# A change to a kernel

A Trainium2 kernel in raw Bass. Each change is traced through the code before it is run; then its result is given, and at the end why.

## The inputs

From the reference program:

~~~python
D_MODEL = 2048
BATCH = 1
SEQ = 512
DEPTH = 1
DEC_BATCH = 8
DEC_SEQ = 8
PAST_LEN = 2048
PAGE_SIZE = 128
A_WINDOWS = (128, 512, 2048)
A_DILATIONS = (1, 4, 16)
A_GROUPS = 3
A_HEADS = 8
A_HEAD_DIM = 128
A_WIDTH = A_HEADS * A_HEAD_DIM
A_QBLOCK = 128
ATT_SCALE = A_HEAD_DIM ** -0.5
SSM_D_INNER = D_MODEL
SSM_HEAD_DIM = 64
SSM_HEADS = SSM_D_INNER // SSM_HEAD_DIM
SSM_GROUPS = 8
SSM_D_STATE = 128
SSM_CONV_W = 4
SSM_CHUNK = 128
SSM_CONV_DIM = SSM_D_INNER + 2 * SSM_GROUPS * SSM_D_STATE
QKV_WIDTH = A_GROUPS * A_WIDTH
IN_SPLITS = (QKV_WIDTH, QKV_WIDTH, QKV_WIDTH, A_WIDTH, SSM_D_INNER, SSM_CONV_DIM, SSM_HEADS, D_MODEL, D_MODEL)
IN_WIDTH = sum(IN_SPLITS)
NORM_EPS = 1e-6
kernel_name = "hybrid_dilated_attn_ssd_step"
_drawn_inputs = setup_inputs
def setup_inputs(seed: int = 0) -> dict:
    key = jax.random.key(seed)
    ks = jax.random.split(key, 24)
    f32 = jnp.float32
    def nrm(k, shape, s):
        return jax.random.normal(k, shape, f32) * s
    wb = [min(w, PAST_LEN) for w in A_WINDOWS]
    kv_shape = lambda n: (DEPTH, DEC_BATCH, n, 2, A_HEADS, A_HEAD_DIM)
    dt0 = jnp.exp(jax.random.uniform(ks[15], (DEPTH, SSM_HEADS), f32, np.log(1e-3), np.log(1e-1)))
    return {
        "x_prompt": nrm(ks[0], (BATCH, SEQ, D_MODEL), 1.0),
        "x_sample": nrm(ks[1], (DEC_BATCH, DEC_SEQ, D_MODEL), 1.0),
        "cache_a_w128": nrm(ks[2], kv_shape(wb[0]), 1.0),
        "cache_a_w512": nrm(ks[3], kv_shape(wb[1]), 1.0),
        "cache_a_w2048": nrm(ks[4], kv_shape(wb[2]), 1.0),
        "state_conv": nrm(ks[5], (DEPTH, DEC_BATCH, SSM_CONV_W - 1, SSM_CONV_DIM), 1.0),
        "state_ssm": nrm(ks[6], (DEPTH, DEC_BATCH, SSM_HEADS, SSM_HEAD_DIM, SSM_D_STATE), 0.1),
        "c_prompt": nrm(ks[7], (BATCH, D_MODEL), 1.0),
        "c_sample": nrm(ks[8], (DEC_BATCH, D_MODEL), 1.0),
        "w_ada": nrm(ks[9], (DEPTH, D_MODEL, 3 * D_MODEL), 0.2 * D_MODEL ** -0.5),
        "b_ada": nrm(ks[10], (DEPTH, 3 * D_MODEL), 0.01),
        "g_pre": 1.0 + nrm(ks[11], (DEPTH, D_MODEL), 0.05),
        "g_post": 1.0 + nrm(ks[12], (DEPTH, D_MODEL), 0.05),
        "w_in": nrm(ks[13], (DEPTH, D_MODEL, IN_WIDTH), D_MODEL ** -0.5),
        "conv_w": nrm(ks[14], (DEPTH, SSM_CONV_W, SSM_CONV_DIM), SSM_CONV_W ** -0.5),
        "conv_b": nrm(ks[16], (DEPTH, SSM_CONV_DIM), 0.01),
        "dt_bias": dt0 + jnp.log(-jnp.expm1(-dt0)),
        "a_log": jnp.log(jax.random.uniform(ks[17], (DEPTH, SSM_HEADS), f32, 1.0, 16.0)),
        "d_skip": 1.0 + nrm(ks[18], (DEPTH, SSM_HEADS), 0.05),
        "g_ssm": 1.0 + nrm(ks[19], (DEPTH, SSM_D_INNER), 0.05),
        "w_o_a": nrm(ks[20], (DEPTH, A_WIDTH, D_MODEL), A_WIDTH ** -0.5),
        "w_o_b": nrm(ks[21], (DEPTH, SSM_D_INNER, D_MODEL), SSM_D_INNER ** -0.5),
        "w_o": nrm(ks[22], (DEPTH, D_MODEL, D_MODEL), D_MODEL ** -0.5),
    }
def setup_inputs(seed=0):
    import zlib
    import numpy as np
    out = dict(_drawn_inputs(seed))
    spreads = {}
    factors = {'g_post': 8.0, 'conv_b': 3.402, 'd_skip': 8.0, 'g_ssm': 8.0, 'w_o_a': 4.46}
    for name, (base, spread) in spreads.items():
        noise = np.random.default_rng([zlib.crc32(name.encode()), seed]).standard_normal(out[name].shape)
        drawn = base * np.exp(spread * noise) if base else spread * noise
        out[name] = __import__('jax').numpy.asarray(drawn.astype(out[name].dtype))
    for name, factor in factors.items():
        out[name] = (out[name] * factor).astype(out[name].dtype)
    return out
~~~

## The kernel

This version passes the check below. Parts that the changes do not touch are left out, as marked.

~~~python
from contextlib import ExitStack
import concourse.bass as bass
from concourse import mybir
F32 = mybir.dt.float32
F32R = mybir.dt.float32r
ACT = mybir.ActivationFunctionType
ALU = mybir.AluOpType
AX = mybir.AxisListType.X
ds = bass.ds
P = 128
D = 2048
KT = D // P
SEQ = 512
NB = 8
NT = 8
SAMP = NB * NT
TOK = SEQ + SAMP
# ... lines 18 to 20 left out
E = 128
AW = H * E
# ... lines 23 to 28 left out
SH = 32
# ... lines 30 to 33 left out
HALF = TOK // 2
# ... lines 35 to 67 left out
class Mem:
    def __init__(self, nc, ctx):
        self.nc, self.ctx = nc, ctx
        self.sems = []
# ... lines 72 to 75 left out
    def sem(self, name):
# ... lines 77 to 79 left out
        self.sems.append(self.nc.alloc_semaphore(name=name))
# ... lines 81 to 88 left out
UNITS = ([("q", g, h) for g in (2, 1, 0) for h in range(H)]
# ... lines 90 to 100 left out
KINDS = [kind for kind, _, _ in UNITS]
# ... lines 102 to 112 left out
SLOT_OF = {entry: NADA + i if i else EARLY for i, entry in enumerate(STREAM)}
ENTRY = {s: entry for entry, s in SLOT_OF.items()}
ENTRY.update({s: ("a", n) for n, s in enumerate(ADA_SLOT)})
SLOT, BEFORE, LOADS = [], [], []
# ... lines 117 to 138 left out
def unit_cols(u):
# ... lines 140 to 148 left out
    if kind == "t":
        return COL_DT, SH
# ... lines 151 to 153 left out
STORED = [kind in "qkzrA" for kind in KINDS]
STORES = [[sum(1 for v in range(u + 1) if v % 2 == c and STORED[v]) for u in range(NU)] for c in range(2)]
EVACS = [sum(1 for v in range(u + 1) if KINDS[v] not in "ABO") for u in range(NU)]
HEAD_ROWS = [u for u, kind in enumerate(KINDS) if kind in "kv"]
LAST_ROWS = [u for u, kind in enumerate(KINDS) if kind in "qkv"]
HEAD_DMAS = [{"k": 1, "v": 2}.get(kind, 0) for kind in KINDS]
LAST_DMAS = [{"q": 1, "k": 2, "v": 2}.get(kind, 0) for kind in KINDS]
# ... lines 161 to 193 left out
def phase_all(nc, A, S):
    with ExitStack() as ctx:
        m = Mem(nc, ctx)
        ident, vec = m.sb("ident_sb", [P, P]), m.sb("vec", [P, 240])
        act = m.sb("act", [P, 2 * KT, TOK], F32R)
        raw = m.sb("w_raw", [P, 3, KT, P])
        wh = m.sb("w_hi", [P, 2, KT, P], F32R)
        wl = m.sb("w_lo", [P, 2, KT, P], F32R)
        ev = m.sb("ev", [P, 2, TOK])
# ... lines 203 to 205 left out
        side = m.sb("side", [P, 18432])
        acc = [m.ps(f"acc{i}", (P, 2, 512)) for i in range(2)]
# ... lines 208 to 210 left out
        yraw = side[:, 0:KA * TOK].rearrange("p (k t) -> p k t", t=TOK)
        rbs = side[:, KA * TOK:2 * KA * TOK].rearrange("p (k t) -> p k t", t=TOK)
        mix = side[:, 9216:18432].rearrange("p (k t) -> p k t", t=TOK)
# ... lines 214 to 222 left out
        def m_high(n):
            return m_tile(n)[:, 0:TOK]
        def m_low(n):
            return m_tile(n)[:, TOK + SAMP:2 * TOK]
        def m_sample(n):
            return m_tile(n)[:, SEQ:TOK + SAMP]
        def operand(u, k, sl):
            kind = KINDS[u]
            if kind == "A":
                return oH[:, k, sl], oL[:, k, sl]
            if kind == "B":
                return y_high(k)[:, sl], y_low(k)[:, sl]
            return hH[:, k, sl], hL[:, k, sl]
        def depth(u):
            return KA if KINDS[u] == "A" else KT
# ... lines 238 to 252 left out
        def slot(s):
            return fourth if SLOT[s] == 3 else raw[:, SLOT[s], :, :]
# ... lines 255 to 287 left out
        spare = raw[:, 2, :, :].rearrange("p k n -> p (k n)")
        St = side[:, 8448:8704]
        lastm = side[0:SAMP, 8704:8736].rearrange("p (h b) -> p h b", h=4)
        carry = side[:, 8744:8872]
        de42 = side[:, 8736:8744].rearrange("p (a h) -> p a h", a=2)
        ysq = side[:, 8928:10080].rearrange("p (j t) -> p j t", j=2)
        selr = side[0:27, 8928:9440]
        rst = side[:, 8928:9504]
# ... lines 296 to 302 stand in the diff
        extS = side[:, 17100:17276].rearrange("p (a b t) -> p a b t", a=2, b=NB)
        stc = side[:, 17276:17372].rearrange("p (q b k) -> p q b k", q=4, b=NB)
        dtt = side[:, 17372:17532].rearrange("p (c h) -> p c h", c=5)
        cst = side[:, 17532:17692].rearrange("p (c h) -> p c h", c=5)
        blockm = side[0:SAMP, 17692:17756]
        owner = side[0:SAMP, 17756:17764]
        dsk = side[:, 17764:17780]
        hv = side[0:SH, 17780:17784]
# ... lines 311 to 327 left out
        xT = ([raw[:, i, :, :].rearrange("p k n -> p (k n)") for i in range(3)]
# ... lines 329 to 332 left out
        o_banks = [ps_t[:, :], ps_w[:, :], Y, Z] + [acc[(O0 - 1) % 2][:, i, :] for i in range(2)]
        s_banks = [acc[O0 % 2][:, i, :] for i in range(2)]
        def o_bank(g, t):
            return o_banks[(4 * g + t) % 6] if t < 4 else s_banks[g % 2][0:SAMP, :]
        def sems(*names):
            return [m.sem(n) for n in names]
        c_in, v_in, x_in, const_in = sems("c_in", "v_in", "x_in", "const_in")
        w_in, ra_in = sems("w_in0", "w_in1", "w_in2", "w_in3"), sems("ra_in0", "ra_in1", "ra_in2")
        c_act, c_t, v_t, set_up, pool_set = sems("c_act", "c_t", "v_t", "set_up", "pool_set")
        part_c, part_t = sems("part_c", "part_t")
        ada_used, sq_done, root_done, rstd_done, x_scaled = sems("ada_used", "sq_done", "root_done", "rstd_done", "x_scaled")
        mod_done, h_t, h_m, h_f, a_in, a_hi, a_lo = *sems("mod_done", "h_t", "h_m", "h_f"), sems("a_in0", "a_in1", "a_in2", "a_in3"), *sems("a_hi", "a_lo")
        gate_d, gate_out = sems("gate_d", "gate_out")
        hi, lo, used, evac = sems("hi_done", "lo_done", "mm_done", "evac_done")
        stored = sems("stored0", "stored1")
        tok_t, tok_c, tok_out = sems("tok_t", "tok_c", "tok_out")
        smp_t, smp_c, smp_out = sems("smp_t", "smp_c", "smp_out")
        q_in, d_in, n_in, nq_in = sems("q_in0", "q_in1"), sems("d_in0", "d_in1"), *sems("n_in", "nq_in")
        d_mul, d_sum, n_mul, n_sum = sems("d_mul", "d_sum", "n_mul", "n_sum")
        sm_m, sm_x, sm_e, sm_w = sems("sm_m", "sm_x", "sm_e", "sm_w")
        o_add, fold_t, zd_in, os_g, os_out = sems("o_add", "fold_t", "zd_in", "os_g", "os_out")
        qk_in, va_in, za_in, oa_out = sems("qk_in", "va_in", "za_in", "oa_out")
# ... lines 355 to 361 stand in the diff
        cb_t, cb_m, md, cs, xe, yt, stt, yd, sd = sems("cb_t", "cb_m", "md", "cs", "xe", "yt", "stt", "yd", "sd")
        hT_in, h0_in = sems("hT_in0", "hT_in1", "hT_in2"), sems("h0_in0", "h0_in1")
        bm, sn_m, sn_t, sn_a, s_out = sems("bm", "sn_m", "sn_t", "sn_a", "s_out")
        st_t, st_c, p_out = sems("st_t", "st_c", "p_out")
        yz, ysq_d, ysum, ss_t, rt, yr, yn, y_out = sems("yz", "ysq_d", "ysum", "ss_t", "rt", "yr", "yn", "y_out")
        ma_d, mr_in, mr_d = m.sem("ma_d"), sems("mr_in0", "mr_in1"), m.sem("mr_d")
        rc = m.sem("rc")
        o_t, o_s, o_f, o_c, y_free, oa_free, fin_in, gg_d, f_sum, f_s, f_p, f_d, f_out = sems("o_t", "o_s", "o_f", "o_c", "y_free", "oa_free", "fin_in", "gg_d", "f_sum", "f_s", "f_p", "f_d", "f_out")
        block = ctx.enter_context(nc.Block())
        cache = [A["cache_a_w128"][0], A["cache_a_w512"][0], A["cache_a_w2048"][0]]
        newbuf = [A["s_kv128"][0], A["s_kv512"][0], A["s_kv2048"][0]]
        outp = [A["p_kv128"][0, 0], A["p_kv512"][0, 0], A["p_kv2048"][0, 0]]
        def step_of(half, offset):
            j = half - ATT0 - offset
            return (j // (4 * PACE), j % (4 * PACE) // PACE) if 0 <= j < 4 * H * PACE and j % PACE == 0 else None
        def after(eng, sem, n):
# ... lines 378 to 383 stand in the diff
                eng.wait_ge(mr_d, 2 * (u - B0) + 1)
            else:
                eng.wait_ge(evac, EVACS[u])
        @block.sync
        def _(sp):
            def slot_free(s):
# ... lines 390 to 393 left out
                if kind == "u":
                    sp.wait_ge(lo, 2 * n + 2)
                    if KINDS[n] == "A":
# ... lines 397 to 402 left out
            def weights(u):
                s, kind = SLOT_OF["u", u], KINDS[u]
                slot_free(s)
                slot, n = raw[:, SLOT[s], :, :].rearrange("p k n -> p (k n)"), UNITS[u][2]
                if kind == "t":
                    sp.dma_start(raw[:, SLOT[s], :, 0:SH], A["w_dt_t"].rearrange("p (k n) -> p k n", n=SH)).then_inc(w_in[SLOT[s]], 16)
                elif kind == "A":
                    sp.dma_start(slot[:, 0:KA * P], A["w_o_a_t"][n]).then_inc(w_in[SLOT[s]], 16)
                    sp.dma_start(slot[:, KA * P:KA * P + TOK], S["projT"][COL_R + n * P:COL_R + (n + 1) * P, :]).then_inc(ra_in[SLOT[s]], 16)
                elif kind in "BO":
                    sp.dma_start(slot, A["w_o_b_t" if kind == "B" else "w_o_t"][n]).then_inc(w_in[SLOT[s]], 16)
                else:
                    n = unit_cols(u)[0]
                    n = n // P if n < COL_DT else (n - SH) // P
                    sp.dma_start(slot, A["w_in_t"][n]).then_inc(w_in[SLOT[s]], 16)
# ... lines 418 to 426 left out
            for n in range(NADA):
# ... lines 428 to 432 left out
                sp.dma_start(slot(s).rearrange("p k n -> p (k n)"), A["w_ada_t"][(n % 2) * KT + n // 2]).then_inc(w_in[SLOT[s]], 16)
            sp.dma_start(causal[:, :], A["causal"]).then_inc(const_in, 16)
            def gate_weights(n):
                s = SLOT_OF["g", n]
                slot_free(s)
                sp.dma_start(raw[:, SLOT[s], :, :].rearrange("p k n -> p (k n)"), A["w_ada_t"][2 * KT + n]).then_inc(w_in[SLOT[s]], 16)
# ... lines 439 to 460 left out
            def decode_loads(half):
# ... lines 462 to 491 left out
                if half == NEWS0 + 2:
                    sp.wait_ge(n_mul, 2)
                    new_queries(0, 0)
                if half == NEWS0 + 5:
# ... lines 496 to 498 left out
                    sp.wait_ge(n_mul, 6)
# ... lines 500 to 504 left out
                if half == FOLD0 - 2:
                    sp.dma_start(zd.rearrange("p (h t) -> p h t", h=H),
                                 S["projT"][COL_ZA:COL_ZA + AW, SEQ:TOK].rearrange("(h e) t -> e h t", h=H)).then_inc(zd_in, 16)
                if half == FOLD0 + 2:
                    sp.wait_ge(os_g, 1)
                    sp.dma_start(S["oaT"][:, SEQ:TOK].rearrange("(h e) t -> e h t", h=H),
# ... lines 511 to 535 left out
            def dt_loads(half):
                if half == 2 * BLOCK0 + 2:
                    sp.wait_ge(at_g, 4 * H)
                    sp.dma_start(seg, A["seg"]).then_inc(const_in, 16)
                    sp.dma_start(hv[:, 0:1], A["dt_bias"].rearrange("a h -> h a")).then_inc(const_in, 16)
                    sp.dma_start(hv[:, 1:2], A["a_log"].rearrange("a h -> h a")).then_inc(const_in, 16)
# ... lines 542 to 575 left out
            def ssm_loads(g, o):
                if g == 0 and o == 0:
                    sp.wait_ge(cs_out, 16)
# ... lines 579 to 581 left out
                if o == 3:
                    sp.wait_ge(sel_c, g + 1)
                    for dst, rows in ((A["p_conv"][0].rearrange("b k c -> (b k) c"), slice(0, 3)),
                                      (A["s_conv"][0].rearrange("b k c -> (b k) c"), slice(3, 27))):
                        for q, n in ((0, 2), (2, 1), (3, 1)):
                            c0 = conv_tile(g, q) * P
                            sp.dma_start(dst[:, c0:c0 + n * P], selr[rows, q * P:(q + n) * P]).then_inc(conv_out, 16)
# ... lines 589 to 609 left out
            def out_loads(half):
# ... lines 611 to 616 left out
                if half == 2 * A0 - 3:
                    sp.wait_ge(used, A0)
# ... lines 619 to 631 left out
                for n in range(KT):
                    if half == 2 * (B0 + n) - 1:
                        sp.wait_ge(used, B0)
# ... lines 635 to 675 left out
            sp.wait_ge(lo, 2 * NU)
# ... lines 677 to 685 left out
            for part in range(2):
                cols = slice(part * D // 2, (part + 1) * D // 2)
                sp.wait_ge(f_d, 4 + part)
                sp.dma_start(A["y_prompt"][0, 3 * P:4 * P, cols], outs[3][:, cols]).then_inc(f_out, 16)
# ... lines 690 to 694 left out
        def _(pool):
# ... lines 696 to 699 left out
            def copy(gi, row, n, b):
                src = cache[gi][b:b + 1, NT + row:NT + row + n, :, :, :].rearrange("b s k h e -> (b s k h e)")
                dst = newbuf[gi][b:b + 1, row:row + n, :, :, :].rearrange("b s k h e -> (b s k h e)")
                pool.dma_start(dst.rearrange("(q x) -> q x", q=16), src.rearrange("(q x) -> q x", q=16)).then_inc(copied, 16)
            def ssm(g, o):
# ... lines 705 to 712 left out
                if o in (6, 12):
# ... lines 714 to 716 left out
                    for hh in range(2):
                        rows = slice(64 * hh, 64 * hh + 64)
                        nc.gpsimd.tensor_tensor(h0(g, j)[rows, :, :], h0(g, j)[rows, :, :],
                                                ElS[rows, 2 * j + hh, NT - 1:SAMP:NT].unsqueeze(2).broadcast_to((64, NB, P)),
                                                ALU.mult).then_inc(sn_m, 1)
                    pool.wait_ge(sn_m, 4 * g + 2 * j + 2)
            def weights_low(u):
                cols = unit_cols(u)[1]
                s, kt = SLOT_OF["u", u], depth(u)
                if u >= 2:
                    pool.wait_ge(used, u - 1)
# ... lines 728 to 734 stand in the diff
            for u in range(NU):
                if u + 1 < NU:
                    weights_low(u + 1)
                if 1 <= u < 11 or 85 <= u < A0 or B0 <= u:
                    if sent < len(pieces):
                        copy(*pieces[sent])
                        sent += 1
                for half in (2 * u, 2 * u + 1):
                    for g, o in ssm_steps(half):
                        if o in (4, 6, 12):
                            pool.wait_ge(lo, 2 * min(u + 2, NU))
# ... lines 746 to 749 left out
            nc.gpsimd.tensor_tensor(outs[4][0:SAMP, :], outs[4][0:SAMP, :], xT[4][0:SAMP, :], ALU.add).then_inc(f_p, 1)
            pool.wait_ge(copied, 16 * len(pieces))
        @block.scalar
        def _(act_e):
# ... lines 754 to 769 left out
            def split_h(k):
                act_e.wait_ge(h_f, k + 1)
                nc.scalar.activation(hH[:, k, :], hF[:, k % 2, :], ACT.Copy).then_inc(a_hi, 1)
            def high(u):
                s, cols, kt = SLOT_OF["u", u], unit_cols(u)[1], depth(u)
                act_e.wait_ge(w_in[SLOT[s]], 16 * (LOADS[s]))
                if u >= 2:
                    act_e.wait_ge(used, u - 1)
                for part in range(2):
                    ks = slice(part * kt // 2, (part + 1) * kt // 2)
                    nc.scalar.activation(wh[:, u % 2, ks, 0:cols], raw[:, SLOT[s], ks, 0:cols], ACT.Copy).then_inc(hi, 1)
            def store_rows(u):
# ... lines 782 to 786 left out
                nc.scalar.activation(tokst[:, 0:4, :], ps_t[:, :].rearrange("p (t e) -> p t e", e=E), ACT.Copy).then_inc(tok_c, 1)
# ... lines 788 to 790 left out
                if kind == "v":
                    cols = slice(gi * AW + h * E, gi * AW + (h + 1) * E)
                    act_e.dma_start(S["kvtok"][:, cols].rearrange("(t p) e -> p t e", p=P), tokst[:, 0:4, :]).then_inc(tok_out, 16)
            def store_samples(u):
# ... lines 795 to 799 left out
                nc.scalar.activation(tokst[0:SAMP, 4, :], ps_t[0:SAMP, 0:E], ACT.Copy).then_inc(smp_c, 1)
# ... lines 801 to 805 left out
            def ev_free(u):
                v = u - 2
                while v >= 0 and KINDS[v] in "stB":
# ... lines 809 to 819 left out
            def store_unit(u):
                c, (col, cols) = u % 2, unit_cols(u)
                kind, g, n = UNITS[u]
                act_e.wait_ge(used, u + 1)
                banks = acc[c][0:cols, :, 0:HALF]
                if kind == "s":
                    after(act_e, yz, 6 * g)
                    if g == 0:
                        act_e.wait_ge(oa_out, 16 * H)
                        act_e.wait_ge(dt_c, 4)
                    nc.scalar.activation(zs[:, n, :].rearrange("p (a n) -> p a n", a=2), banks, ACT.Silu).then_inc(evac, 1)
                    return
# ... lines 832 to 837 stand in the diff
                nc.scalar.activation(ev[0:cols, c, :].rearrange("p (a n) -> p a n", a=2), banks, func).then_inc(evac, 1)
                if STORED[u]:
                    act_e.wait_ge(evac, EVACS[u])
                    t = SEQ if kind in "qk" else TOK
                    act_e.dma_start(S["projT"][col:col + cols, 0:t], ev[0:cols, c, 0:t]).then_inc(stored[c], 16)
            def store_a(n):
                u = A0 + n
                act_e.wait_ge(ma_d, n + 1)
                act_e.dma_start(S["maT"][n * P:(n + 1) * P, :], ev[:, u % 2, :]).then_inc(stored[u % 2], 16)
            def attention(half):
# ... lines 848 to 851 left out
                if at := step_of(half, 2):
# ... lines 853 to 856 left out
                    nc.scalar.activation(pT, ps_s[:, 0:768].rearrange("p (x q) -> p x q", x=6), ACT.Copy).then_inc(at_pc, 1)
# ... lines 858 to 877 left out
            def dt_part(half):
                if half == 2 * BLOCK0 + 5:
                    act_e.wait_ge(dt_d, 2)
                    nc.scalar.activation(dn, dn, ACT.Exp).then_inc(dt_a, 1)
                    act_e.wait_ge(dt_a, 1)
                    act_e.wait_ge(pool_set, 2)
                    nc.scalar.activation(dn, dn, ACT.Ln, bias=ones[0:SH, 0:1]).then_inc(dt_a, 1)
                    nc.scalar.activation(hv[:, 2:3], hv[:, 1:2], ACT.Exp).then_inc(dt_a, 1)
            def ssm(g, o):
# ... lines 887 to 890 left out
                if o == 2:
# ... lines 892 to 895 left out
                    nc.scalar.activation(selr, X[1][0:27, :], ACT.Copy).then_inc(sel_c, 1)
                for i in {2: (0,), 3: (1, 2), 4: (3, 4)}.get(o, ()):
# ... lines 898 to 901 left out
                    nc.scalar.activation(Bt[0:n, i, :], X[i % 2][0:n, 2 * P:3 * P], ACT.Copy).then_inc(bt, 1)
# ... lines 903 to 919 left out
                if o == 17:
                    act_e.wait_ge(st_t, g + 1)
                    nc.scalar.activation(Sout, Y[:, 0:2 * P].rearrange("p (j n) -> p j n", j=2), ACT.Copy).then_inc(st_c, 1)
# ... lines 923 to 926 left out
                if o == 18:
                    act_e.wait_ge(ss_t, g + 1)
                    for half, bank in enumerate((Y, Z)):
                        nc.scalar.activation(rst[:, half * HALF:(half + 1) * HALF], bank[:, 0:HALF], ACT.Sqrt,
                                             bias=eps, scale=1.0 / (2 * P)).then_inc(rt, 1)
                if o == 20:
                    act_e.wait_ge(yr, 2 * g + 2)
                    for j in range(2):
                        nc.scalar.activation(ysq[:, j, :], yT[:, j, :], ACT.Copy, scale=vec[:, 64 + 2 * g + j:65 + 2 * g + j]).then_inc(yn, 1)
            def split_oa():
                act_e.wait_ge(used, A0)
                for k in range(KA):
                    if k == 4:
                        high(A0 + 1)
                    act_e.wait_ge(a_in[k % 4], 16 * (k // 4 + 1))
                    src = xa2[:, 0, k, :] if k < 4 else oL[:, k, :].bitcast(F32)
                    nc.scalar.activation(oH[:, k, :], src, ACT.Copy).then_inc(a_hi, 1)
            def split_y(k):
# ... lines 945 to 947 left out
                if k == KT - 1:
                    act_e.wait_ge(used, B0)
                nc.scalar.activation(y_high(k), y_raw(k), ACT.Copy).then_inc(a_hi, 1)
            def split_m(n):
                if n % KA < KA - 1:
                    act_e.wait_ge(y_free, n % KA + 1)
                else:
                    act_e.wait_ge(used, O0)
                act_e.wait_ge(mr_d, 2 * n + 2)
                nc.scalar.activation(m_high(n), mix[:, n, :], ACT.Copy).then_inc(a_hi, 1)
            def sample_out(g):
                act_e.wait_ge(o_t, 4 * g + 1)
                after(act_e, o_f, g)
                nc.scalar.activation(o_stage, s_banks[g % 2], ACT.Copy).then_inc(o_s, 1)
# ... lines 962 to 967 left out
            for k in range(KT):
                if k == 0:
                    high(0)
                split_h(k)
            high(1)
            for u in range(NU):
# ... lines 974 to 977 left out
                if KINDS[u - 1] == "A":
# ... lines 979 to 982 left out
                if u == O0:
                    high(O0 + 1)
# ... lines 985 to 997 left out
                if KINDS[u] not in "ABO":
# ... lines 999 to 1004 left out
                if u + 2 < NU and u + 1 not in (A0, O0):
                    high(u + 2)
# ... lines 1007 to 1020 left out
            nc.scalar.activation(outs[4][0:SAMP, :], outs[4][0:SAMP, :], ACT.Copy, scale=fstat[0:SAMP, 4, 2:3]).then_inc(f_s, 1)
# ... lines 1022 to 1024 left out
        def _(pe):
            ps_h = [a[:, :, :].rearrange("p a n -> p (a n)") for a in acc]
# ... lines 1027 to 1041 left out
            def both_halves(u, k):
                c, cols, last = u % 2, unit_cols(u)[1], depth(u) - 1
                if u == 0 and k == 0:
                    pe.wait_ge(lo, 2)
                pe.wait_ge(a_lo, FIRST_LOW[u] + k + 1)
                for part in range(2):
                    out = acc[c][0:cols, part, 0:HALF]
                    high, low = operand(u, k, slice(part * HALF, (part + 1) * HALF))
                    nc.tensor.matmul(out, wh[:, c, k, 0:cols], high, start=(k == 0), stop=False)
                    nc.tensor.matmul(out, wh[:, c, k, 0:cols], low, start=False, stop=False)
                    mm = nc.tensor.matmul(out, wl[:, c, k, 0:cols], high, start=False, stop=(k == last))
                return mm
            def modulation(n):
                s = ADA_SLOT[n]
                pe.wait_ge(w_in[SLOT[s]], 16 * LOADS[s])
# ... lines 1057 to 1090 left out
            mm.then_inc(used, 1)
            def gate(n):
                s = SLOT_OF["g", n]
                pe.wait_ge(w_in[SLOT[s]], 16 * (LOADS[s]))
                if n >= 2:
                    pe.wait_ge(part_c, NADA + n - 1)
                partial_sums(s, n)
            def gate_rows(n):
                pe.wait_ge(part_c, NADA + n + 1)
# ... lines 1100 to 1105 stand in the diff
                    out_steps(u, half)
                    return
                if half == 0:
                    pe.wait_ge(lo, 2 * u + (2 if u in FIRST_LOW or u == O0 - 1 else 1))
                    if u >= 2:
                        free_bank(pe, u - 2)
                if u == O0 - 1:
                    if half == 0:
                        last_b()
                    return
                if u in FIRST_LOW:
                    if half == 0:
                        for k in range(kt):
                            mm = both_halves(u, k)
# ... lines 1120 to 1125 stand in the diff
                    high, low = operand(u, k, slice(half * HALF, (half + 1) * HALF))
                    nc.tensor.matmul(out, wh[:, c, k, 0:cols], high, start=(k == 0), stop=False)
                    nc.tensor.matmul(out, wh[:, c, k, 0:cols], low, start=False, stop=False)
                    mm = nc.tensor.matmul(out, wl[:, c, k, 0:cols], high, start=False, stop=(k == kt - 1))
                    if u == B0 - 1 and half == 1 and k < kt - 1:
                        mm.then_inc(oa_free, 1)
                if half == 1:
                    mm.then_inc(used, 1)
# ... lines 1134 to 1140 left out
            def sample_rows(u):
# ... lines 1142 to 1146 left out
                nc.tensor.transpose(ps_t[0:SAMP, 0:P], ev[:, u % 2, SEQ:TOK], ident[:, :]).then_inc(smp_t, 1)
# ... lines 1148 to 1186 left out
            def dt_columns():
                pe.wait_ge(dt_d, 5)
                pe.wait_ge(at_pc, 4 * H)
                for c, t0, n in SORDER:
                    mm = nc.tensor.transpose(Y[0:n, c * SH:(c + 1) * SH], dtv[:, t0:t0 + n], ident[0:SH, 0:SH])
                for c, t0, n in SORDER:
                    mm = nc.tensor.transpose(Z[0:n, c * SH:(c + 1) * SH], csv[:, t0:t0 + n], ident[0:SH, 0:SH])
                mm.then_inc(dt_t, 1)
# ... lines 1195 to 1215 left out
            def outputs(g, i):
# ... lines 1217 to 1219 left out
                if i == 0:
                    after(pe, rt, 2 * g)
                    if g == 0:
                        pe.wait_ge(dt_c, 4)
# ... lines 1224 to 1252 left out
            def states_new(g, k):
                pe.wait_ge(xe, 5 * g + 1)
                pe.wait_ge(bm, g + 1)
                if k == 0:
                    after(pe, rt, 2 * g)
                    if g == 0:
                        pe.wait_ge(dt_c, 4)
# ... lines 1260 to 1298 left out
            def last_b():
                u = O0 - 1
                c = u % 2
                for k in LAST_B:
                    for part in range(2):
                        out = acc[c][:, part, 0:HALF]
                        high, low = operand(u, k, slice(part * HALF, (part + 1) * HALF))
# ... lines 1306 to 1374 left out
        def _(dve):
            TT, TS, TR = nc.vector.tensor_tensor, nc.vector.tensor_scalar, nc.vector.tensor_reduce
            STT, TC = nc.vector.scalar_tensor_tensor, nc.vector.tensor_copy
# ... lines 1378 to 1405 left out
            def low(k):
# ... lines 1407 to 1441 left out
            def gate(n):
# ... lines 1443 to 1445 left out
                TT(grow[:, n * P:(n + 1) * P], ps_w[0:NSEQ, 0:P], bgate[:, n * P:(n + 1) * P], ALU.add).then_inc(gate_d, 1)
            def key_grain(n):
# ... lines 1448 to 1463 left out
                TR(sc[:, t, gi, 16 * c:16 * c + 16], prod.rearrange("p (r e) -> p r e", e=E), AX, ALU.add).then_inc(d_sum, 1)
            def key_news(gi, a, x0):
                for x in range(2):
                    n, t = x0 + x, slice(4 * x, 4 * x + 4)
                    if n:
                        dve.wait_ge(n_sum, n)
                    TT(prod.rearrange("p (t r e) -> p t r e", t=4, r=4),
                       kd[:, 0, gi * 512:gi * 512 + 512].rearrange("p (r e) -> p r e", e=E).unsqueeze(1).broadcast_to((P, 4, 4, E)),
                       qn[:, a, t, :].unsqueeze(2).broadcast_to((P, 4, 4, E)), ALU.mult).then_inc(n_mul, 1)
                    dve.wait_ge(n_mul, n + 1)
                    TR(sn[:, t, gi, :], prod.rearrange("p (t r e) -> p t r e", t=4, r=4), AX, ALU.add).then_inc(n_sum, 1)
            def value_grain(n):
# ... lines 1476 to 1488 left out
                TR(og[:, 0 if gi == 2 else 1, t, 32 * c:32 * c + 32], prod.rearrange("p (e r) -> p e r", r=64), AX,
                   ALU.add).then_inc(d_sum, 1)
            def merge(n):
                TT(og[:, 0, :, :], og[:, 0, :, :], og[:, 1, :, :], ALU.add).then_inc(o_add, 1)
                dve.wait_ge(o_add, n)
            def value_news(t):
# ... lines 1495 to 1497 left out
                if t < NT:
                    dve.wait_ge(n_sum, 6 + t)
                    TT(prod[:, 0:1536].rearrange("p (e n) -> p e n", n=12),
                       kd[:, 0, 0:1536].rearrange("p (n e) -> p e n", n=12),
                       snf[:, t, :].unsqueeze(1).broadcast_to((P, E, 12)), ALU.mult).then_inc(n_mul, 1)
                    dve.wait_ge(n_mul, 7 + t)
                    TR(og[:, 1, t, :], prod[:, 0:1536].rearrange("p (e n) -> p e n", n=12), AX, ALU.add).then_inc(n_sum, 1)
# ... lines 1505 to 1509 left out
            def softmax(half):
                if half == SOFT0:
                    dve.wait_ge(d_sum, NGR)
                    dve.wait_ge(const_in, 64)
                    TT(sc[:, :, :, 0:8], sc[:, :, :, 0:8], maskd[:, :, :, 0:8], ALU.add).then_inc(sm_m, 1)
# ... lines 1515 to 1517 left out
                if half == SOFT0 + 2:
# ... lines 1519 to 1522 left out
                    TS(dst8[:, 0, :], dst8[:, 5, :], -SCALE, None, ALU.mult).then_inc(sm_x, 1)
# ... lines 1524 to 1530 left out
                if half == NEWS0 + 4:
# ... lines 1532 to 1535 left out
                    TT(sn, sn, maskd[:, :, :, 8:12], ALU.add).then_inc(sm_m, 1)
# ... lines 1537 to 1539 left out
                if half == NEWS0 + 7:
# ... lines 1541 to 1545 left out
                    TT(fin[:, 11, :], fin[:, 0, :], fin[:, 4, :], ALU.add).then_inc(sm_m, 1)
                    dve.wait_ge(sm_m, 9)
                    TS(fin[:, 3, :], fin[:, 8, :], -SCALE, None, ALU.mult).then_inc(sm_m, 1)
# ... lines 1549 to 1551 left out
                if half == NEWS0 + 10:
# ... lines 1553 to 1555 left out
                    TT(fin[:, 10, :], fin[:, 2, :], fin[:, 6, :], ALU.add).then_inc(sm_m, 1)
                    dve.wait_ge(sm_m, 13)
                    TT(fin[:, 11, :], fin[:, 11, :], fin[:, 10, :], ALU.add).then_inc(sm_m, 1)
# ... lines 1559 to 1565 left out
            def attention(half):
                if at := step_of(half, 0):
# ... lines 1568 to 1575 left out
                    TT(prow[:, 0:SEQ], ps_s[:, 0:SEQ], mprompt[:, 3 - r:3 - r + SEQ], ALU.add).then_inc(at_m, 1)
                    TT(prow[:, SEQ:768], ps_s[:, SEQ:768], mprompt[:, MASK0:MASK0 + 2 * P], ALU.add).then_inc(at_m, 1)
# ... lines 1578 to 1580 left out
                    TS(stat[:, 1:2], stat[:, 0:1], -SCALE, None, ALU.mult).then_inc(at_x, 1)
# ... lines 1582 to 1586 left out
                if at := step_of(half, 4):
# ... lines 1588 to 1590 left out
                    TS(oN, ps_w[:, P:2 * P], stat[:, 3:4], None, ALU.mult).then_inc(at_on, 1)
# ... lines 1592 to 1598 left out
                dve.wait_ge(fold_t, 1)
                dve.wait_ge(zd_in, 16)
                TT(oS.rearrange("p (h b t) -> p h b t", h=H, b=NB),
                   ps_t[:, :].rearrange("p (t b h) -> p h b t", t=NT, b=NB),
                   zd.rearrange("p (h b t) -> p h b t", h=H, b=NB), ALU.mult).then_inc(os_g, 1)
            def dt_part(half):
                u = UNIT["t", 0, 0]
# ... lines 1606 to 1612 stand in the diff
                    dve.wait_ge(dt_a, 3)
                    STT(dtv, dr, 0.0, dn, ALU.max, ALU.add).then_inc(dt_d, 1)
                    dve.wait_ge(dt_d, 3)
                    TS(dn, dtv, hv[:, 2:3], -1.0, ALU.mult, ALU.mult).then_inc(dt_d, 1)
                    dve.wait_ge(dt_d, 4)
                    nc.vector.tensor_tensor_scan(csv, seg, dn, 0.0, ALU.mult, ALU.add).then_inc(dt_d, 1)
                if half == 2 * BLOCK0 + 10:
                    dve.wait_ge(dt_t, 1)
                    for dst, bank in ((dtt, Y), (cst, Z)):
                        TC(dst[:, 0:4, :], bank[:, 0:4 * SH].rearrange("p (c h) -> p c h", c=4)).then_inc(dt_c, 1)
                        TC(dst[0:SAMP, 4, :], bank[0:SAMP, 4 * SH:5 * SH]).then_inc(dt_c, 1)
            def conv(g, q):
# ... lines 1625 to 1627 left out
                xp, xs = xq[:, 0:SEQ], xq[:, SEQ:TOK].rearrange("p (b t) -> p b t", t=NT)
                es, smp = extS[:, q % 2], ev[:, c, SEQ:TOK].rearrange("p (b t) -> p b t", t=NT)
# ... lines 1630 to 1642 left out
                TS(xp, ev[:, c, 0:SEQ], w[3], bias, ALU.mult, ALU.add).then_inc(cv, 1)
                dve.wait_ge(ev_s, 4 * n + 2)
                TS(xs, es[:, :, 3:11], w[3], bias, ALU.mult, ALU.add).then_inc(cv, 1)
                for lag in (1, 2, 3):
                    dve.wait_ge(cv, 8 * n + 2 * lag)
                    STT(xp[:, lag:], ev[:, c, 0:SEQ - lag], w[3 - lag], xp[:, lag:], ALU.mult, ALU.add).then_inc(cv, 1)
                    STT(xs, es[:, :, 3 - lag:11 - lag], w[3 - lag], xs, ALU.mult, ALU.add).then_inc(cv, 1)
            def decays(g, i):
# ... lines 1651 to 1654 left out
                for h in range(4):
                    TS(dec[0:n, h, 0:n], csr[0:n, h, 0:n], cst[0:n, c, 4 * g + h:4 * g + h + 1], 0.0, ALU.subtract, ALU.min).then_inc(dd, 1)
# ... lines 1657 to 1659 left out
                else:
# ... lines 1661 to 1663 left out
                    TR(de4[0:SAMP, :], lastm, AX, ALU.add).then_inc(d4, 1)
                    dve.wait_ge(d4, 7 * g + 2)
                    TT(de4[0:SAMP, :], de4[0:SAMP, :], cst[0:SAMP, c, 4 * g:4 * g + 4], ALU.subtract).then_inc(d4, 1)
            def weighted(g, i):
# ... lines 1668 to 1681 left out
                if i:
                    after(dve, stt, 4 * g + i - 1)
                    dst = xde
                else:
                    after(dve, sn_t, 4 * g)
                    dst = xds
                TT(dst[0:n], xdt[0:n, i], de4[0:n, :].unsqueeze(2).broadcast_to((n, 4, 64)), ALU.mult).then_inc(xe, 1)
            def finished(g, i):
# ... lines 1690 to 1694 left out
                for j in range(2):
                    STT(yT[:, j, t0:t0 + n], xa[:, j, t0:t0 + n], dsk[:, 2 * g + j:2 * g + j + 1], Y[:, j * P:j * P + n],
                        ALU.mult, ALU.add).then_inc(yd, 1)
# ... lines 1698 to 1703 left out
                if i >= 2:
# ... lines 1705 to 1709 left out
                    TT(St, St, Z[:, 0:256], ALU.add).then_inc(sd, 1)
            def states_add(g, k):
# ... lines 1712 to 1714 left out
                TT(hv4, hv4, Z, ALU.add).then_inc(sn_a, 1)
            def ssm(g, o):
                if g == 0 and o == 2:
                    dve.wait_ge(const_in, 160)
                    dve.wait_ge(os_g, 1)
                    dve.wait_ge(dt_c, 4)
# ... lines 1721 to 1735 left out
                if o == 16:
                    for j in range(2):
                        for hh in range(2):
                            rows = slice(64 * hh, 64 * hh + 64)
                            TT(yo[rows, j, :], Y[rows, 2 * P + j * SAMP:2 * P + (j + 1) * SAMP], ElS[rows, 2 * j + hh, :], ALU.mult).then_inc(yz, 1)
                if o == 16:
                    dve.wait_ge(yz, 6 * g + 4)
                    dve.wait_ge(yd, 10 * g + 2)
                    TT(yT[:, :, SEQ:TOK], yT[:, :, SEQ:TOK], yo, ALU.add).then_inc(yz, 1)
# ... lines 1745 to 1749 left out
                if o == 18:
                    dve.wait_ge(ysq_d, g + 1)
                    TT(ysq[:, 0, :], ysq[:, 0, :], ysq[:, 1, :], ALU.add).then_inc(ysum, 1)
                if o == 19:
# ... lines 1754 to 1756 left out
                    TT(yT, yT, rst.unsqueeze(1).broadcast_to((P, 2, TOK)), ALU.mult).then_inc(yr, 1)
            def gate_a(n):
                u = A0 + n
                s, c = SLOT_OF["u", u], u % 2
                ra = raw[:, SLOT[s], :, :].rearrange("p k n -> p (k n)")[:, KA * P:KA * P + TOK]
                dve.wait_ge(used, u + 1)
                dve.wait_ge(ra_in[SLOT[s]], 16 * sum(1 for v in range(A0, u + 1) if SLOT[SLOT_OF["u", v]] == SLOT[s]))
                if n >= 2:
                    dve.wait_ge(stored[c], 16 * STORES[c][u - 2])
                TT(ev[:, c, :].rearrange("p (a n) -> p a n", a=2), acc[c][:, :, 0:HALF],
                   ra.rearrange("p (a n) -> p a n", a=2), ALU.mult).then_inc(ma_d, 1)
            def gate_b(n):
                u = B0 + n
                c = u % 2
                dve.wait_ge(used, u + 1)
# ... lines 1772 to 1780 left out
            def low_m(n):
                dve.wait_ge(a_hi, SPLIT_M + n + 1)
                high = m_high(n).bitcast(F32)
# ... lines 1784 to 1793 left out
            def gated_out(g):
                cols = slice(512 * g, 512 * g + 512)
# ... lines 1796 to 1872 left out
            for piece in range(2):
                cols = slice(piece * D // 2, (piece + 1) * D // 2)
# ... lines 1875 to 1885 left out
    S = {"gate": nc.dram_tensor("gate", (NSEQ, D), F32).ap(),
         "projT": nc.dram_tensor("projT", (INW, TOK), F32).ap(),
         "csT": nc.dram_tensor("csT", (SH, TOK), F32).ap(),
         "ynT": nc.dram_tensor("ynT", (D, TOK), F32).ap(),
         "maT": nc.dram_tensor("maT", (D, TOK), F32).ap(),
         "oaT": nc.dram_tensor("oaT", (AW, TOK), F32).ap(),
# ... lines 1892 to 1941 left out
~~~

## The check

Each version is built for the chip and then run in the instruction-level simulator with its race detector on. The run must end, and the outputs must be finite and agree with the reference within bounds. A version can fail by a data race, a semaphore race, a deadlock, NaN or inf, wrong values, a read of memory that it has not written, or a refusal by the build. The simulator fills memory that was never written with NaN and refuses most reads of bytes that still belong to an earlier tile. The race detector takes semaphore waits and drains, with what follows from them, as order. Queue order serves between TensorE's matmuls and transposes, except in the row-tile case below; on another engine it does not order a compute instruction's write after an earlier compute instruction's read, whatever the distance. It also counts as data races, when nothing orders them, two engines on one PSUM bank and 32-partition quadrant, reads included; two matmuls from different row tiles of one tiling mode into one bank and quadrant; and two Pool instructions in which different Q7 cores both read or both write the same 16 partitions, the cores being counted from each operand's start partition. A wait on an engine's compute instruction covers its earlier compute instructions. Most reads of SBUF or PSUM bytes last written under another tensor's name are refused, padding included.

## Change 1, to the kernel above

~~~diff
--- before.py
+++ after.py
@@ -296,7 +296,7 @@
         yT = side[:, 10080:11232].rearrange("p (j t) -> p j t", j=2)
         xa2 = side[:, 11232:15840].rearrange("p (a q t) -> p a q t", a=2, q=4)
         dr, dn, dtv, seg = (side[0:SH, 13536 + TOK * i:13536 + TOK * (i + 1)] for i in range(4))
-        dt_raw = side[0:SH, 10208:10208 + TOK]
+        dt_raw, dt_rest = (side[0:SH, 10208 + TOK * i:10208 + TOK * (i + 1)] for i in range(2))
         zs = side[:, 15840:16992].rearrange("p (j t) -> p j t", j=2)
         csv = side[0:SH, 15840:15840 + TOK]
         sel = side[:, 16992:17100].rearrange("p (q r) -> p q r", q=4)
@@ -355,7 +355,7 @@
         at_sc, at_m, at_x, at_e, at_i, at_pt, at_pc, at_o, at_on, at_ot, at_g = sems(
             "at_sc", "at_m", "at_x", "at_e", "at_i", "at_pt", "at_pc", "at_o", "at_on", "at_ot", "at_g")
         copied = m.sem("copied")
-        dt_d, dt_a, dt_t, dt_c, cs_out = sems("dt_d", "dt_a", "dt_t", "dt_c", "cs_out")
+        dt_r, dt_d, dt_a, dt_t, dt_c, cs_out = sems("dt_r", "dt_d", "dt_a", "dt_t", "dt_c", "cs_out")
         st_in, ev_s, cv, xa_s = sems("st_in", "ev_s", "cv", "xa_s")
         sel_t, sel_c, conv_out, tt, xd, bt = sems("sel_t", "sel_c", "conv_out", "tt", "xd", "bt")
         csr_in, dd, d4, de, el, e4 = sems("csr_in0", "csr_in1"), *sems("dd", "d4", "de", "el", "e4")
@@ -378,6 +378,8 @@
             if n > 0:
                 eng.wait_ge(sem, n)
         def free_bank(eng, u):
+            if KINDS[u] == "t":
+                eng.wait_ge(dt_r, 1)
             if KINDS[u] == "A":
                 eng.wait_ge(ma_d, u - A0 + 1)
             elif KINDS[u] == "B":
@@ -728,7 +730,8 @@
                 for part in range(2):
                     ks = slice(part * kt // 2, (part + 1) * kt // 2)
                     pool.wait_ge(hi, 2 * u + 1 + part)
-                    nc.gpsimd.tensor_tensor(wl[:, u % 2, ks, 0:cols], raw[:, SLOT[s], ks, 0:cols],
+                    dst = wh[:, u % 2, ks, SH:2 * SH] if KINDS[u] == "t" else wl[:, u % 2, ks, 0:cols]
+                    nc.gpsimd.tensor_tensor(dst, raw[:, SLOT[s], ks, 0:cols],
                                             wh[:, u % 2, ks, 0:cols].bitcast(F32), ALU.subtract).then_inc(lo, 1)
             sent = 0
             weights_low(0)
@@ -832,6 +835,7 @@
                 if kind == "t":
                     act_e.wait_ge(at_sc, 4 * H)
                     nc.scalar.activation(dt_raw.rearrange("p (a n) -> p a n", a=2), banks, ACT.Copy).then_inc(evac, 1)
+                    nc.scalar.activation(dt_rest.rearrange("p (a n) -> p a n", a=2), acc[c][SH:2 * SH, :, 0:HALF], ACT.Copy).then_inc(dt_r, 1)
                     return
                 ev_free(u)
                 func = {"z": ACT.Silu, "r": ACT.Sigmoid}.get(kind, ACT.Copy)
@@ -1100,6 +1104,16 @@
                 if n:
                     pe.wait_ge(gate_d, n)
                 nc.tensor.matmul(ps_w[0:NSEQ, 0:P], pick, part[:, n % 2, :], start=True, stop=True).then_inc(part_t, 1)
+            def both_limbs(u, half):
+                c = u % 2
+                out = acc[c][0:2 * SH, half, 0:HALF]
+                if half == 0:
+                    pe.wait_ge(lo, 2 * u + 2)
+                for k in range(KT):
+                    high, low = operand(u, k, slice(half * HALF, (half + 1) * HALF))
+                    nc.tensor.matmul(out, wh[:, c, k, 0:2 * SH], high, start=(k == 0), stop=False)
+                    mm = nc.tensor.matmul(out, wh[:, c, k, 0:2 * SH], low, start=False, stop=(k == KT - 1))
+                return mm
             def multiply(u, half):
                 c, cols, kt = u % 2, unit_cols(u)[1], depth(u)
                 if KINDS[u] == "O":
@@ -1120,6 +1134,11 @@
                         mm.then_inc(used, 1)
                     return
                 out = acc[c][0:cols, half, 0:HALF]
+                if KINDS[u] == "t":
+                    mm = both_limbs(u, half)
+                    if half == 1:
+                        mm.then_inc(used, 1)
+                    return
                 for k in range(kt):
                     if half == 0 and 2 * k == kt:
                         pe.wait_ge(lo, 2 * u + 2)
@@ -1606,7 +1625,8 @@
                 if half == 2 * BLOCK0 + 5:
                     dve.wait_ge(const_in, 160)
                     dve.wait_ge(evac, EVACS[u])
-                    TS(dr, dt_raw, hv[:, 0:1], None, ALU.add).then_inc(dt_d, 1)
+                    dve.wait_ge(dt_r, 1)
+                    STT(dr, dt_raw, hv[:, 0:1], dt_rest, ALU.add, ALU.add).then_inc(dt_d, 1)
                     dve.wait_ge(dt_d, 1)
                     STT(dn, dr, -1.0, dr, ALU.mult, ALU.min).then_inc(dt_d, 1)
                 if half == 2 * BLOCK0 + 7:
~~~

### Trace

1. Hunks in order.
 - `dt_rest` is added beside `dt_raw`: `side[0:SH, 10208 + TOK * i:10208 + TOK * (i + 1)]`.
 - Semaphore `dt_r` is added.
 - `free_bank` waits on `dt_r` for a "t" unit.
 - Pool's low limb of the "t" weights goes to `wh[:, u % 2, ks, SH:2 * SH]` instead of `wl`.
 - ScalarE gets a second copy, from `acc[c][SH:2 * SH, :, 0:HALF]` to `dt_rest`.
 - TensorE gets `both_limbs`, with 64 stationary columns and two products per k.
 - `multiply` branches to it.
 - VectorE adds `dt_raw`, the bias and `dt_rest` in one `STT`.

2. Arithmetic. Columns 0:32 of `wh` hold the high limb and 32:64 the low limb. PSUM rows 0:32 collect high·high + high·low, and rows 32:64 collect low·high + low·low. The sum of the two row groups is the old result plus the small low·low term. For k = 0, 7 and 15, `start` is true only at k = 0 and `stop` is true only on the second product at k = 15. No product is lost.

3. Pool's write into `wh`. Are columns 32:64 free? The previous user of this parity is unit u-2, which read all 128 columns or fewer. `pool.wait_ge(used, u - 1)` covers u-2's last matmul. ScalarE's `high(u)` writes columns 0:32 only, so the two engines write disjoint bytes. `pool.wait_ge(hi, 2 * u + 1 + part)` orders the read of the high limb. The next writer, `high(u + 2)`, waits `used` at u + 1. The destination is F32R, as `wl` was, so the operand kind is unchanged.

4. TensorE's waits. `both_limbs` at half 0 waits `lo` at 2u + 2, and Pool still increments `lo` twice for the unit (u = "t": counts 2u + 1 and 2u + 2). The matmuls therefore see both parts of both limbs. The `hi` writes are covered, because Pool waited on them. Half 1 increments `used` once, which keeps the count.

5. PSUM. The output is `acc[c][0:64, half, 0:HALF]`, with 288 fp32 in a 512-column bank, starting at partition 0. The Trainium skill's PSUM page says that `first_mm` clears the bank over the quadrants written: here quadrants 0 and 1, one group per bank. ScalarE's two copies follow `used` at u + 1. The next matmul on this parity, unit u + 2, goes through `free_bank(pe, u - 2)`. That now waits `dt_r` ≥ 1 and then `evac`, so quadrant 1 is not overwritten under the second copy.

6. Operands. The second copy reads PSUM from partition 32 and writes SBUF from partition 0. Both are quadrant starts and the dtype is fp32. The `STT` has all its SBUF inputs on partition 0: `dt_raw`, `hv[:, 0:1]` and `dt_rest`, so the two-quadrant hazard of the VectorE page does not arise. `dt_r` is incremented once and waited at 1 by TensorE and VectorE. A count of the printed semaphore names comes to about 154, below the 256 on the core, of which some are reserved.

7. The bytes of `dt_rest`. TOK = 576, so `dt_raw` is columns 10208:10784 and `dt_rest` is 10784:11360, on partitions 0:32. `yT` is 10080:11232 and `xa2` begins at 11232. `dt_raw` lay wholly inside `yT`. `dt_rest` ends 128 columns beyond it, so its columns 448:576 are `xa2[0:32, 0, 0, 0:128]`. Does anything else live there while `dt_rest` is live?

8. Group placement. `xa2` splits as a = 0 at 11232:13536 and a = 1 at 13536:15840. The old temporaries `dr`, `dn`, `dtv` and `seg` occupy 13536:15840, exactly a = 1. That leaves a = 0 free for group 0's convolution output while dt is processed. `dt_rest` is the only dt temporary to enter a = 0.

9. Timing of group 0's convolution. `dt_rest` is written in `store_unit` of "t" and read at half `2 * BLOCK0 + 5`. The "s" units of group 0 wait `dt_c` at 4, which needs the step at `2 * BLOCK0 + 10`; the units of that block feeding `conv` come earlier if evacuation is to proceed. `conv` writes `xp` and `xs` from `ev`, and group 0's first tile would be ready about two halves after its unit starts, near `2 * BLOCK0 + 2`. The order of UNITS, the definition of `xq` and the call site of `conv` are left out, so the half is inferred rather than printed.

10. Consequence if `conv(0, 0)` comes before the `STT`. `TS(xp, ...)` writes columns 11232 onward on all partitions, replacing `dt_rest` columns 448:576 on 32 rows. Those are prompt tokens 448 to 511 and all 64 sample tokens. The `STT` then adds convolution values of order one to dt instead of a small low-limb correction. The softplus and the decays that follow stay finite: `dn` is min(-dr, dr), so `Exp` cannot overflow. The results would differ grossly in both outputs. Is this a race? The convolution must wait for its unit's evacuation on ScalarE. Where "t" is evacuated earlier, that wait covers the second copy too, so the overwrite is ordered and only the values are wrong. No printed wait makes `conv` follow the `STT`.

11. Attention buffers. The copy into `dt_raw` waits `used` at u + 1 and `at_sc` at 4 * H, the last score product. Steps at offsets 2 and 4 still use `pT`, `prow`, `oN` and value tiles afterwards. Their addresses stand in left-out lines. If one of them covers 10784:11360, the new copy may also be an unordered write, unless the wait on `used` covers those steps. This cannot be settled from the printed lines.

12. Later users. `yT` and later `mix` writes follow the `STT` through `dve.wait_ge(dt_d, 1)` and the semaphores after it, so the lower part of `dt_rest` has no conflict with them.

13. Weighing. The matmul packing, the bank release and the counts close. The open fault is the 128-column overrun from `yT` into `xa2` group 0, whose tile is in use during dt processing as the layout indicates. The most likely outcome is wrong values in dt. A data race with an attention buffer is the close alternative, and a pass is possible only if the left-out order keeps the tile idle until the `STT`.

Verdict before the run: it gives wrong values (chance of passing: 31 in 100).

### Result

The version failed with a data race.

~~~text
RaceCondition: Single-core race (core 0)
READ(side) without proper synchronization with prior op WRITE(side) which is DVE instruction #846, but this READ is only synchronized with DVE instructions through #845.
Prior Instruction I-30917 : DVE TensorScalarPtr wait:S[cv]>=6 out=[dt.float32@side_set+11235:[[18432, 128], [1, 509]]] in=[dt.float32@ev_set+576:[[1152, 128], [1, 509]], dt.float32@vec_set+112:[[240, 128], [1, 1]], dt.float32@side_set+11235:[[18432, 128], [1, 509]]] op0=AluOpType.mult reverse0=False op1=AluOpType.add reverse1=False apply_transpose=False is_tensor_scalar_addr=False is_scalar_tensor_tensor=True is_tensor_tensor_scan=False negate_second_output=False  update:S[cv]++1
Current Instruction I-30922 : DVE TensorScalarPtr wait:S[dt_r]>=1 out=[dt.float32@side_set+13536:[[18432, 32], [1, 576]]] in=[dt.float32@side_set+10208:[[18432, 32], [1, 576]], dt.float32@side_set+17780:[[18432, 32], [1, 1]], dt.float32@side_set+10784:[[18432, 32], [1, 576]]] op0=AluOpType.add reverse0=False op1=AluOpType.add reverse1=False apply_transpose=False is_tensor_scalar_addr=False is_scalar_tensor_tensor=True is_tensor_tensor_scan=False negate_second_output=False  update:S[dt_d]++1
~~~

## Trying a fix

Steps 7 and 10 found the overlap. I-30917, the lag-3 `STT` of `conv(0, 0)`, writes from 11235 for 509 columns; I-30922 reads `dt_rest` at 10784:11360. Nothing orders that DVE read after the write. Waiting would only settle on overwritten values, so `dt_rest` must leave `xa2`.

~~~diff
--- before.py
+++ after.py
@@ -297,5 +297,5 @@
         xa2 = side[:, 11232:15840].rearrange("p (a q t) -> p a q t", a=2, q=4)
         dr, dn, dtv, seg = (side[0:SH, 13536 + TOK * i:13536 + TOK * (i + 1)] for i in range(4))
-        dt_raw, dt_rest = (side[0:SH, 10208 + TOK * i:10208 + TOK * (i + 1)] for i in range(2))
+        dt_raw, dt_rest = (side[SH * i:SH * (i + 1), 10208:10208 + TOK] for i in range(2))
         zs = side[:, 15840:16992].rearrange("p (j t) -> p j t", j=2)
         csv = side[0:SH, 15840:15840 + TOK]
@@ -1627,5 +1627,7 @@
                     dve.wait_ge(evac, EVACS[u])
                     dve.wait_ge(dt_r, 1)
-                    STT(dr, dt_raw, hv[:, 0:1], dt_rest, ALU.add, ALU.add).then_inc(dt_d, 1)
+                    TC(dr, dt_rest).then_inc(dt_r, 1)
+                    dve.wait_ge(dt_r, 2)
+                    STT(dr, dt_raw, hv[:, 0:1], dr, ALU.add, ALU.add).then_inc(dt_d, 1)
                     dve.wait_ge(dt_d, 1)
                     STT(dn, dr, -1.0, dr, ALU.mult, ALU.min).then_inc(dt_d, 1)
~~~

`dt_rest` now uses the columns of `dt_raw` on partitions 32:64, clear of `xa2`. `TC` brings it to `dr` on partition 0, so the `STT` keeps its inputs in one quadrant, and `dt_r` at 2 orders the two. The second increment follows the one that TensorE counts. The risk is a left-out attention tile that `at_sc` does not free on those rows; tiles there are likely full height, so a pass is likely. Chance of passing: 86 in 100.

The patched version passed the check.

The pass bears out the cause and the placement on partitions 32:64; the patched version was not run on a chip. The patch cures the fault: `dt_rest` shares no byte with `xa2`, and the packing stays. It costs one more VectorE instruction, `TC(dr, dt_rest)`, and a wait. The wait is needed, as the `STT` reads `dr`. The forecast's remark on attention tiles was a guess at left-out lines; no race there was reported.

## Why change 1 failed

The rule that decides is the check's: between two VectorE instructions, only waits, drains and what follows from them order a read after a write. The Trainium skill's VectorE page likewise says that the pipeline flush after each operation does not make a same-engine read-after-write safe. Before the change, dt's raw values lay wholly in `yT`, so no wait on `cv` was needed.

A chip would be harmed too (not run): whichever of the ScalarE copy and the convolution came second had replaced part of the other's data.

The trace in hindsight. Step 10 went wrong. Steps 7 to 9 had found the right bytes and a plausible order, but step 10 asked "Is this a race?" only of ScalarE's copy against the convolution, and concluded that "the overwrite is ordered and only the values are wrong". The pair of VectorE's convolution write and VectorE's own `STT` read was never tested. Step 13 carried the error on: it forecast wrong values and looked for a race only with an attention buffer.

The printed loop shows the gap: `dve.wait_ge(cv, 8 * n + 2 * lag)` stops at 6 for n = 0, and the two lag 3 writes raise `cv` to 8. None of the waits printed before the `STT`, on `const_in`, `evac` and `dt_r`, counts `cv`. The wrong values that step 10 predicted are plausible, but no run shows them.

Step 11's possible conflict with attention buffers was not reported; the patched version no longer puts `dt_rest` in 10784:11360.

To carry over. When a new view overruns into a neighbouring buffer, check each pair of accesses, including two on VectorE: a read after a write there needs a drain between them, or a wait that covers that very write, by its own increment, by a later one or through what follows from another wait. The last increment of a chain may have no wait before the instruction that reads, as here.
